# Two-stage transformer stack with mixed token mixers and conditioned feed-forward layers

A Trainium2 kernel in Tile, and a series of changes to it. Each change is traced through the code, then its result is given.

The kernel holds 256 rows as two 128-row tiles and sends them through four layers of `first_block`, each a feed-forward, a mixer and a second feed-forward, and then through `second_block`. The weights that `wload` fetches arrive by DMA in `raw` tiles, are split into a high and a low part on the Scalar and Vector engines, and meet the split, transposed activations in three matmuls per row tile and 128-row block of weights that accumulate in PSUM. Two generators run beside the layers: `ffn` advances `modulation`, which builds the `mods` columns mostly on the Vector engine, and `fill` advances `context_ffn` inside and after the mixers, which reads those columns. Both generators take slots from tags "ma" and "gate", with two slots each, and `finish` shares tag "ps" with the banks of `ffn`. Tracked reads and writes order the engines, and tiles of one tag take their slots in code order.

## The inputs

The reference program's inputs, by name, type and shape:

~~~text
x: float32 [1, 256, 1024]
ffn1_norm: float32 [4, 1024]
ffn1_w_gu: float32 [4, 1024, 5632]
ffn1_w_down: float32 [4, 2816, 1024]
mix_norm: float32 [4, 1024]
ffn2_norm: float32 [4, 1024]
ffn2_w_gu: float32 [4, 1024, 5632]
ffn2_w_down: float32 [4, 2816, 1024]
gdn_w_in: float32 [2, 1024, 4112]
gdn_conv: float32 [2, 4, 3072]
gdn_a_log: float32 [2, 8]
gdn_dt_bias: float32 [2, 8]
gdn_norm: float32 [2, 128]
gdn_w_out: float32 [2, 1024, 1024]
sb_w_in: float32 [1, 1024, 3072]
sb_w_out: float32 [1, 1024, 1024]
dsa_w_in: float32 [1, 1024, 744]
dsa_cq_norm: float32 [1, 384]
dsa_ckv_norm: float32 [1, 256]
dsa_kidx_norm: float32 [1, 64]
dsa_w_uq: float32 [1, 384, 1024]
dsa_w_qidx: float32 [1, 384, 512]
dsa_w_uk: float32 [1, 256, 768]
dsa_w_uv: float32 [1, 256, 1024]
dsa_w_out: float32 [1, 1024, 1024]
final_norm: float32 [1024]
c_2: float32 [1, 1024]
ctx_2: float32 [1, 256, 1024]
c_ctx_2: float32 [1024]
w_mod_2: float32 [2, 1024, 9216]
b_mod_2: float32 [2, 9216]
norm_g_2: float32 [2, 3, 1024]
ffn_w_in_2: float32 [2, 2, 1024, 5632]
ffn_w_out_2: float32 [2, 2, 2816, 1024]
mix_w_in_2: float32 [1, 1024, 3600]
na_rpb_2: float32 [1, 8, 15, 31]
ml_gate_b_2: float32 [1, 4, 2, 2]
ml_head_g_2: float32 [1, 4, 128]
mix_w_out_2: float32 [1, 1024, 1024]
sg_w_in_2: float32 [1, 1024, 4096]
sg_ln_g_2: float32 [1, 2048]
sg_ln_b_2: float32 [1, 2048]
sg_w_s_2: float32 [1, 8, 128, 128]
sg_b_s_2: float32 [1, 8, 128]
sg_w_out_2: float32 [1, 2048, 1024]
final_g_2: float32 [1024]
~~~

## The kernel

This version passes the check below. Parts that the changes do not touch are left out, as marked.

~~~python
import math
from contextlib import ExitStack, contextmanager
import numpy as np
import concourse.bacc as bacc
import concourse.bass as bass
import concourse.tile as tile
from concourse import bass_utils, mybir
F32 = mybir.dt.float32
F32R = mybir.dt.float32r
AF = mybir.ActivationFunctionType
ALU = mybir.AluOpType
AX = mybir.AxisListType
PSUM = bass.MemoryType.PSUM
D = 1024
NT = 2
FF = 2816
EPS = 1e-6
FILL = (1, 0, 1, 2, 4)
QUOTA = (2, 1, 1, 2)
NEG = -1e30
def units_of(rows, groups):
    out = []
    for cols in groups:
        width = sum(w for _, w in cols)
        nk = min(2 * (1024 // width), rows // 128)
        out.append([(k0, min(nk, rows // 128 - k0), cols)
                    for k0 in range(0, rows // 128, nk)])
    return out
def weave(main, other, every):
    n = 0
    for _ in main:
        n += 1
        if n % every == 0:
            next(other, None)
    for _ in other:
        pass
def skewed(n, *stages):
    for step in range(n + len(stages) - 1):
        for s in reversed(range(len(stages))):
            if 0 <= step - s < n:
                stages[s](step - s)
def window_bias(rpb):
    rows, width, kw = 4, 64, 16
    cols = np.arange(width)
    first = np.clip(cols - kw // 2, 0, width - kw)
    out = np.full((8, rows, width, rows, width), NEG, rpb.dtype)
    for i in range(rows):
        for a in range(rows):
            for q in range(width):
                ks = first[q] + np.arange(kw)
                out[:, i, q, a, ks] = rpb[:, a - i + 7, ks - q + kw - 1]
    return out.reshape(8, NT, 128, 256).transpose(1, 2, 0, 3)
class Weights:
    def __init__(self, net, name, array, groups):
        rows = array.shape[0]
        self.groups = units_of(rows, groups)
        n = sum(len(g) for g in self.groups)
        packed = np.zeros((n, 128, 2048), np.float32)
        i = 0
        self.first = []
        for g in self.groups:
            self.first.append(i)
            for k0, nk, cols in g:
                width = sum(w for _, w in cols)
                at = 0
                view = packed[i, :, :nk * width].reshape(128, nk, width)
                for c0, w in cols:
                    view[:, :, at:at + w] = array[k0 * 128:(k0 + nk) * 128, c0:c0 + w].reshape(
                        nk, 128, w).transpose(1, 0, 2)
                    at += w
                i += 1
        self.ap = net.input(name, packed)
class Net:
    def __init__(self, nc, inputs):
        self.nc = nc
        self.inputs = inputs
        self.arrays = {}
        self.n = self.quota = 0
        self.ticks = 6
        self.mods = {}
        self.fresh = False
        self.background = self.filler = iter(())
    def input(self, name, array):
        array = np.ascontiguousarray(array)
        self.arrays[name] = array
        return self.nc.dram_tensor(name, array.shape, mybir.dt.from_np(array.dtype),
                                   kind="ExternalInput").ap()
    def start(self, tc, ctx):
        self.tc = tc
        nc = self.nc
        pool = lambda name, bufs, **k: ctx.enter_context(tc.tile_pool(name=name, bufs=bufs, **k))
        self.cp = pool("consts", 1)
        self.rawp = pool("raw", 3)
        self.hip = pool("whi", 4)
        self.lop = pool("wlo", 4)
        self.p4 = pool("slot4", 17)
        self.p2 = pool("slot2", 10)
        self.p1 = pool("slot1", 15)
        self.sp = pool("small", 30)
        self.gp = pool("gates", 2)
        self.mp = pool("modacc", 2)
        self.acc = pool("acc", 4, space=PSUM)
        self.cx = pool("context", 6)
        self.ps = pool("ps", 4, space=PSUM)
        i = np.arange(128)
        part, free = i[:, None], i[None, :]
        blk = np.arange(32)
        tables = {
            "ident": part == free,
            "ones": np.ones((128, 128)),
            "le": part <= free,
            "lt": part < free,
            "gt": part > free,
            "ge": part >= free,
            "ident32": part % 32 == blk[None, :],
        }
        tables["after"] = (part < free) * NEG
        tables["before"] = (part > free) * NEG
        for b in (1, 2, 4, 8, 16):
            r, c = part % 32 // b, blk[None, :] // b
            tables[f"level{b}"] = (c % 2 == 1) & (r == c - 1)
        width = sum(v.shape[1] for v in tables.values())
        src = self.input("c_tables", np.concatenate([v.astype(np.float32) for v in tables.values()], 1))
        self.tables = self.cp.tile([128, width], F32, name="tables")
        nc.sync.dma_start(self.tables, src)
        at = 0
        for k, v in tables.items():
            setattr(self, k, self.tables[:, at:at + v.shape[1]])
            at += v.shape[1]
        self.mhalf = self.cp.tile([128, 1], F32, name="mhalf")
        nc.vector.memset(self.mhalf, -0.5)
    def t4(self, shape, name="a", dtype=F32):
        return self.p4.tile(shape, dtype, name=self.uid(name), tag="s4")
    def t2(self, shape, name="b", dtype=F32):
        return self.p2.tile(shape, dtype, name=self.uid(name), tag="s2")
    def t1(self, shape, name="c", dtype=F32):
        return self.p1.tile(shape, dtype, name=self.uid(name), tag="s1")
    def ts(self, n, name="s"):
        return self.sp.tile([128, n], F32, name=self.uid(name), tag="sm")
    def bank(self, shape=(128, 512), name="p"):
        return self.ps.tile(list(shape), F32, name=self.uid(name), tag="ps")
    def uid(self, s):
        self.n += 1
        return f"{s}_{self.n}"
    def wload(self, w, g, u0=0, u1=None):
        nc = self.nc
        out = []
        for j, (k0, nk, cols) in list(enumerate(w.groups[g]))[u0:u1]:
            width = sum(c for _, c in cols)
            n = nk * width
            raw = self.rawp.tile([128, 2048], F32, name=self.uid("raw"), tag="raw")
            nc.sync.dma_start(raw[:, :n], w.ap[w.first[g] + j][:, :n])
            step = -(-nk // 2)
            for a in range(0, nk, step):
                kn = min(step, nk - a)
                hi = self.hip.tile([128, kn, width], F32R, name=self.uid("wh"), tag="wh")
                lo = self.lop.tile([128, kn, width], F32R, name=self.uid("wl"), tag="wl")
                part = raw[:, a * width:(a + kn) * width].rearrange("p (k c) -> p k c", k=kn)
                nc.scalar.activation(hi, part, AF.Copy)
                nc.vector.tensor_sub(lo, part, hi)
                out.append((k0 + a, kn, hi, lo))
        return out
    def mm3(self, out, xh, xl, wh, wl, start, stop):
        t = self.nc.tensor
        t.matmul(out, xh, wh, start=start, stop=False)
        t.matmul(out, xh, wl, start=False, stop=False)
        t.matmul(out, xl, wh, start=False, stop=stop)
    def mmk(self, outs, xts, units, c0, c1, first=True, last=True, by_tile=False):
        if by_tile:
            for out, xt in zip(outs, xts):
                self.mmk([out], [xt], units, c0, c1, first, last)
            return
        for j, (k0, nk, hi, lo) in enumerate(units):
            for k in range(nk):
                for out, (xh, xl) in zip(outs, xts):
                    self.mm3(out, xh[:, k0 + k], xl[:, k0 + k], hi[:, k, c0:c1], lo[:, k, c0:c1],
                             first and j == 0 and k == 0,
                             last and j == len(units) - 1 and k == nk - 1)
    def rstd(self, x, n, eps=EPS):
        nc = self.nc
        ss, r = self.ts(1), self.ts(1)
        junk = self.t4([128, x.shape[-1]], "junk")
        nc.scalar.activation(junk, x, AF.Square, accum_out=ss)
        nc.vector.tensor_scalar(ss, ss, 1.0 / n, eps, op0=ALU.mult, op1=ALU.add)
        nc.gpsimd.tensor_tensor(r, ss, self.mhalf, op=ALU.pow)
        return r
    def parts(self, nk, name):
        make = self.t4 if nk > 4 else self.t2
        return make([128, nk, 128], name + "h", F32R), make([128, nk, 128], name + "l", F32R)
    def split(self, hi, lo, src):
        self.nc.scalar.activation(hi, src, AF.Copy)
        self.nc.vector.tensor_sub(lo, src, hi)
    def transposed(self, x, nk, gain=None, shift=None, name="xt", into=None):
        nc = self.nc
        hi, lo = into or self.parts(nk, name)
        for k0 in range(0, nk, 4):
            kn = min(4, nk - k0)
            pt = self.bank((128, 4, 128), "pt")
            for k in range(kn):
                nc.tensor.transpose(pt[:, k], x[:, (k0 + k) * 128:(k0 + k + 1) * 128], self.ident)
            if gain is None:
                self.split(hi[:, k0:k0 + kn], lo[:, k0:k0 + kn], pt[:, :kn])
                continue
            if shift is not None:
                full = self.t2([128, 4, 128], "xg")
            for k in range(kn):
                g = gain[:, k0 + k:k0 + k + 1]
                if shift is None:
                    nc.scalar.activation(hi[:, k0 + k], pt[:, k], AF.Copy, scale=g)
                    nc.vector.scalar_tensor_tensor(lo[:, k0 + k], pt[:, k], g, hi[:, k0 + k],
                                                   op0=ALU.mult, op1=ALU.subtract)
                else:
                    b = shift[:, k0 + k:k0 + k + 1]
                    nc.scalar.activation(hi[:, k0 + k], pt[:, k], AF.Identity, scale=g, bias=b)
                    nc.vector.tensor_scalar(full[:, k], pt[:, k], g, b, op0=ALU.mult, op1=ALU.add)
                    nc.vector.tensor_sub(lo[:, k0 + k], full[:, k], hi[:, k0 + k])
        return hi, lo
    def ffn(self, x, xts, rs, wgu, wdn, residual):
        nc = self.nc
        nch = 6
        acc = self.accs()
        hts = {}
        def chunk(c):
            for n in range(self.ticks if c else 0):
                if next(self.background, True) and c == 5:
                    break
            if c < 5:
                ug, uu = self.wload(wgu, 2 * c), self.wload(wgu, 2 * c + 1)
                width, g0, u0 = 512, 0, 0
            else:
                ug = uu = self.wload(wgu, 10)
                width, g0, u0 = 256, 0, 256
            sgs = []
            pgs = [self.bank() for _ in range(NT)]
            self.mmk(pgs, xts, ug, 0, 512, by_tile=c == 0)
            for t in range(NT):
                sg = self.t2([128, width], "sg")
                nc.scalar.activation(sg, pgs[t][:, :width], AF.Silu, scale=1.0 if rs is None else rs[t])
                sgs.append(sg)
            pus = [p[:, width:] for p in pgs]
            if c < 5:
                pus = [self.bank() for _ in range(NT)]
                self.mmk(pus, xts, uu, 0, 512)
            for t in range(NT):
                pu, sg = pus[t], sgs[t]
                h = self.t2([128, width], "h")
                if rs is None:
                    nc.vector.tensor_mul(h, pu, sg)
                else:
                    nc.vector.scalar_tensor_tensor(h, pu, rs[t], sg, op0=ALU.mult, op1=ALU.mult)
                hts[c, t] = self.transposed(h, width // 128, name="ht")
        def down(c, n, units, tiles=range(NT)):
            for j, (_, kn, hi, lo) in enumerate(units):
                for k in range(kn):
                    for t in tiles:
                        hh, hl = hts[c, t]
                        kt = kn * j + k
                        s = slice(512 * n, 512 * n + 512) if c == 5 else slice(0, 512)
                        self.mm3(acc[t][n], hh[:, kt], hl[:, kt], hi[:, k, s], lo[:, k, s],
                                 c == 0 and kt == 0, c == 5 and kt == 1)
        chunk(0)
        for c in range(1, nch):
            chunk(c)
            for n in range(2 if c < 5 else 1):
                down(c - 1, n, self.wload(wdn, 2 * (c - 1) + n))
        u4, u5 = self.wload(wdn, 9), self.wload(wdn, 10)
# ... lines 267 to 273 left out
    def accs(self):
        return [[self.acc.tile([128, 512], F32, name=self.uid("acc"), tag="acc") for _ in range(2)]
                for _ in range(NT)]
    def half(self, x, acc, t):
        xn = self.t4([128, D], "x")
        for n in range(2):
            s = slice(n * 512, n * 512 + 512)
            self.nc.vector.scalar_tensor_tensor(xn[:, s], acc[n], 0.5, x[:, s],
                                                op0=ALU.mult, op1=ALU.add)
        return xn
    def ffn_weights(self, name, gu, down):
        groups = []
        for c in range(5):
            groups += [[(512 * c, 512)], [(FF + 512 * c, 512)]]
        groups.append([(2560, 256), (FF + 2560, 256)])
        wgu = Weights(self, name + "_gu", gu, groups)
        wdn = DownWeights(self, name + "_dn", down)
        return wgu, wdn
    def cols(self, name, rows):
        a = np.concatenate([r.reshape(-1, 128) for r in rows], 0).T
        ap = self.input(name, a)
        t = self.cp.tile([128, a.shape[1]], F32, name=name)
        self.nc.sync.dma_start(t, ap)
        return t
    def rms_ffn(self, x, gain, wgu, wdn):
        xts = [self.transposed(x[t], 8, gain) for t in range(NT)]
        rs = [self.rstd(x[t], D) for t in range(NT)]
        return self.ffn(x, xts, rs, wgu, wdn, self.half)
# ... lines 302 to 309 left out
    def normed(self, x, gain):
        xts = [self.transposed(x[t], 8, gain) for t in range(NT)]
        rs = [self.rstd(x[t], D) for t in range(NT)]
        self.fresh = True
        return rs, xts
    def project(self, w, g, xts, use, tiles=range(NT)):
        units = self.wload(w, g)
        width = sum(c for _, c in w.groups[g][0][2])
        ps = [self.acc.tile([128, width], F32, name=self.uid("pj"), tag="acc") for _ in tiles]
# ... lines 319 to 322 left out
    def project_out(self, w, xts, x, residual):
        acc = self.accs()
        for n in range(2):
            last = len(w.groups[n])
            for u in range(0, last, 2):
                units = [(k0 % 8, *more) for k0, *more in self.wload(w, n, u, u + 2)]
                parts = [xt[u // 2] if isinstance(xt, list) else xt for xt in xts]
                self.mmk([a[n] for a in acc], parts, units, 0, 512, u == 0, u + 2 == last,
                         by_tile=n == 1 and u + 2 == last)
        return [residual(x[t], acc[t], t) for t in range(NT)]
    def full(self, x, acc, t):
        xn = self.t4([128, D], "x")
        for n in range(2):
            s = slice(n * 512, n * 512 + 512)
            self.nc.vector.tensor_add(xn[:, s], acc[n], x[:, s])
        return xn
    def halves(self, name, array):
        return Weights(self, name, array, [[(c, 512)] for c in range(0, array.shape[1], 512)])
    @contextmanager
    def table_of_log_and_exp(self, after):
        if self.log_exp is None and after is not None:
            with self.tc.issue_after(after.ins):
                self.log_exp = self.nc.scalar.preload_act_table_set("natural_log_exp_and_others")
        with self.tc.issue_after(self.log_exp.ins):
            yield
    def stick_breaking(self, x, gain, w_in, w_out):
        nc = self.nc
# ... lines 350 to 355 left out
            def use(t, p):
                nat = self.t2([128, 512], "nat")
                nc.scalar.activation(nat, p, AF.Copy, scale=rs[t])
                pt = self.bank((128, 4, 128), "pt")
                for h in range(4):
                    nc.tensor.transpose(pt[:, h], nat[:, h * 128:(h + 1) * 128], self.ident)
                nc.vector.tensor_scalar(dst[:, :, t * 128:(t + 1) * 128], pt, scale, None, op0=ALU.mult)
# ... lines 363 to 401 left out
        def values(g):
            def use(t, p):
                nc.scalar.activation(v[t][:, 4 * g:4 * g + 4].rearrange("p a b -> p (a b)"), p,
                                     AF.Copy, scale=rs[t])
            self.project(w_in, 4 + g, xts, use)
        for g in range(2):
            qt[g] = heads(g, 128 ** -0.5)
            kt[g] = heads(2 + g, 1.0)
            self.fill(FILL[3])
            skewed(4, lambda h: breaks(g, h), lambda h: weights(g, h))
        for g in range(2):
# ... lines 413 to 416 left out
    def gdn(self, x, gain, j):
        nc, inp = self.nc, self.inputs
        H = 8
# ... lines 420 to 429 left out
        def gates(t, p):
            nc.vector.tensor_scalar(ba[:, t], p, rs[t], None, op0=ALU.mult)
# ... lines 432 to 473 left out
            def use(t, p):
                nc.scalar.activation(nat[t], p, AF.Copy, scale=rs[t])
# ... lines 476 to 546 left out
        for g2 in range(2):
# ... lines 548 to 550 left out
            squares(g2, 1)
            self.fill(FILL[0])
            products(g2)
        vn = [self.t4([128, H, 128], "vn") for _ in range(NT)]
        zs = [self.t4([128, H, 128], "z") for _ in range(NT)]
        def rest():
            for g2 in range(2):
                ys = conv_group(4 + g2, e_last)
                yield
                for t in range(NT):
                    pt = self.bank((128, 4, 128), "pt")
                    for c in range(4):
                        nc.tensor.transpose(pt[:, c], ys[c // 2][:, c % 2, t * 128:(t + 1) * 128], self.ident)
                    nc.vector.tensor_mul(vn[t][:, 4 * g2:4 * g2 + 4], pt, inv_nk[
                        :, 8 * t + 4 * g2:8 * t + 4 * g2 + 4, None].to_broadcast([128, 4, 128]))
                yield
            for g2 in range(2):
                def use(t, p):
                    zt = zs[t][:, 4 * g2:4 * g2 + 4]
                    with self.tc.issue_after(e_last.ins):
                        nc.scalar.activation(flat(zt), p, AF.Silu, scale=rs[t])
                    nc.vector.tensor_mul(zt, zt, norm[:, None, :].to_broadcast([128, 4, 128]))
                self.project(w_in, 6 + g2, xts, use)
                yield
        weave(self.inverses(lt_), rest(), 2)
        self.fill(FILL[1])
        wide4 = lambda a: a[:, :, None].to_broadcast([128, 4, 128])
        state = self.t4([128, H, 128], "state")
# ... lines 579 to 581 left out
        for t in range(NT):
            for n in range(2):
                self.fill(FILL[2])
                hs = slice(4 * n, 4 * n + 4)
                rhs = vn[t]
# ... lines 587 to 633 left out
    def inverses(self, lts):
        nc = self.nc
        H = 8
# ... lines 637 to 639 left out
        def tiles(out, lhs, rhs):
            for h in range(H):
                for q in quads:
                    nc.tensor.matmul(out[q, h], lhs[q, h], rhs[q, h], start=True, stop=True)
        def flipped(u):
            t = small("t32")
            nc.vector.transpose(t.rearrange("p a b -> p (a b)"), u.rearrange("p a b -> p (a b)"))
            return t
# ... lines 648 to 654 left out
        for level in (1, 2, 4, 8, 16):
            mask = getattr(self, f"level{level}")
            for t, ld in enumerate(diag):
# ... lines 658 to 668 left out
                us[t] = new
                yield
        for lt, u32 in zip(lts, us):
            t32 = flipped(u32)
# ... lines 673 to 687 left out
            for c, q in enumerate(quads):
# ... lines 689 to 693 left out
                else:
                    nc.vector.tensor_scalar(u64[q, :, 32:], py[q, :, 32:], -1.0, None, op0=ALU.mult)
            yield
            lo, hi = slice(0, 64), slice(64, 128)
            px, py = self.bank((128, H, 64), "px"), self.bank((128, H, 64), "py")
# ... lines 699 to 708 left out
            nc.vector.tensor_scalar(u[lo, :, hi], py[lo], -1.0, None, op0=ALU.mult)
            yield
    def small_input(self, name, array, pool=None):
        ap = self.input(name, array)
        n = int(np.prod(array.shape[1:]))
        make = self.t1 if n <= 256 else self.t2 if n <= 512 else self.t4
        t = make(list(array.shape), name)
        self.nc.sync.dma_start(t, ap)
        return t
    def dsa(self, x, gain):
        nc, inp = self.nc, self.inputs
        H, TOPK = 8, 64
# ... lines 721 to 772 left out
        def queries(t, p):
            nc.scalar.activation(cq[t], p, AF.Copy, scale=rs[t])
            rq[t] = self.rstd(cq[t], 384)
            cqts[t] = self.transposed(cq[t], 3, gains[:, 0:3], name="cq")
# ... lines 777 to 790 left out
        def select(t):
# ... lines 792 to 794 left out
            for h in range(H):
# ... lines 796 to 805 left out
                if h % 4 == 3:
                    yield
            diag = score[:, n - 128:]
            nc.vector.tensor_add(diag, diag, self.after)
            other = self.t1([128, n], "score2")
            src, dst = score, other
            for _ in range(TOPK // 8):
# ... lines 813 to 815 left out
                src, dst = dst, src
            yield
            pen = keep[:, 0:128] if t == 0 else keep[:, 128:384]
            nc.vector.tensor_scalar(pen, src, -2e38, NEG, op0=ALU.is_gt, op1=ALU.mult)
            nc.vector.tensor_add(pen[:, n - 128:], pen[:, n - 128:], self.after)
        def qi_src(qi):
            c = self.t1([128, H, 16], "qis")
            nc.vector.tensor_copy(c, qi[:, :, :16])
            return c
# ... lines 825 to 829 left out
        def flip(nat, dst, t, s):
            pt = self.bank((128, 4, 128), "pt")
            for h in range(4):
                nc.tensor.transpose(pt[:, h], nat[:, h], self.ident)
            nc.scalar.activation(dst[:, :, t * 128:(t + 1) * 128], pt, AF.Copy, scale=s)
        def head_queries(g):
            def use(t, p):
                nat, src = self.t2([128, 4, 128], "qn"), self.t1([128, 4, 32], "qs")
                p = p.rearrange("p (a b) -> p a b", a=4)
                nc.scalar.activation(nat, p, AF.Copy, scale=rq[t])
                nc.vector.tensor_copy(src, nat[:, :, :32])
                rotate(nat, src, t, 16, 0)
                flip(nat, qt[g], t, scale)
            self.project(w_uq, g, cqts, use)
        def head_keys(g):
            def use(t, p):
                nat = self.t2([128, 4, 128], "kn")
                nc.scalar.activation(nat[:, :, 32:], p.rearrange("p (a b) -> p a b", a=4), AF.Copy, scale=rkv[t])
                nc.vector.tensor_copy(nat[:, :, :32], krope[:, t, None, :].to_broadcast([128, 4, 32]))
                flip(nat, kt[g], t, 1.0)
            self.project(w_uk, g, ckts, use)
        def head_values(g):
            def use(t, p):
                nc.scalar.activation(v[t][:, 4 * g:4 * g + 4].rearrange("p a b -> p (a b)"), p,
                                     AF.Copy, scale=rkv[t])
            self.project(w_uv, g, ckts, use)
# ... lines 856 to 869 left out
            nc.vector.reciprocal(d, d)
            for t in range(NT):
                c = slice(0, 128) if t == 0 else slice(128, 384)
                nc.vector.tensor_scalar(s[:, c], s[:, c], d[:, t:t + 1], None, op0=ALU.mult)
        def flips(h):
            s = probs[h]
            pt = self.bank((128, 3, 128), "pt")
            for k in range(3):
                nc.tensor.transpose(pt[:, k], s[:, k * 128:(k + 1) * 128], self.ident)
            probs[h] = self.t2([128, 3, 128], "p")
            nc.scalar.activation(probs[h], pt, AF.Copy)
        def attend(h):
            p = probs[h]
            o = self.bank((128, 256), "o")
            nc.tensor.matmul(o, v[0][:, h], p[:, 0:2].rearrange("p a b -> p (a b)"), start=True, stop=False)
            nc.tensor.matmul(o[:, 128:], v[1][:, h], p[:, 2], start=False, stop=True)
            for t in range(NT):
                hi, lo = ots[t]
                self.split(hi[:, h], lo[:, h], o[:, t * 128:(t + 1) * 128])
        def selections():
            for t in range(NT):
                yield from select(t)
        def heads():
            for make in (head_queries, head_keys, head_values):
                for g in range(2):
                    make(g)
                    yield
        weave(heads(), selections(), 1)
        self.fill(FILL[4])
        skewed(H, scores, flips, attend)
        return self.project_out(w_out, ots, x, self.full)
    def first_block(self, x):
        inp = self.inputs
        self.prepare()
        for i in range(4):
            kind, j = i % 3, i // 3
            gains = self.cols(f"gains{i}", [inp["ffn1_norm"][i], inp["mix_norm"][i], inp["ffn2_norm"][i]])
            before = self.ffn_weights(f"ffn1_{i}", inp["ffn1_w_gu"][i], inp["ffn1_w_down"][i])
            x = self.rms_ffn(x, gains[:, :8], *before)
            gain = gains[:, 8:16]
            self.quota, self.ticks = QUOTA[i], 5
            if kind == 0:
                x = self.gdn(x, gain, j)
            elif kind == 1:
                x = self.stick_breaking(x, gain, self.halves("sb_in", inp["sb_w_in"][j]),
                                        self.halves("sb_out", inp["sb_w_out"][j]))
            else:
                x = self.dsa(x, gain)
            while self.quota:
                self.fill()
            after = self.ffn_weights(f"ffn2_{i}", inp["ffn2_w_gu"][i], inp["ffn2_w_down"][i])
            x = self.rms_ffn(x, gains[:, 16:], *after)
        return self.final(x, "final_norm")
    def cols_input(self, name, array):
        ap = self.input(name, array)
        t = self.cp.tile(list(array.shape), F32, name=name)
        self.nc.sync.dma_start(t, ap)
        return t
    def modulation(self):
        nc, inp = self.nc, self.inputs
        yield True
        cond = self.cols_input("cond", np.concatenate(
            [inp["c_2"].reshape(8, 128).T, inp["c_ctx_2"].reshape(8, 128).T], 1))
        nc.scalar.activation(cond, cond, AF.Silu)
        for l in range(2):
            w = Weights(self, f"w_mod{l}", inp["w_mod_2"][l], [[(c, 512)] for c in range(0, 9216, 512)])
            b = self.cols_input(f"b_mod{l}", np.concatenate(
                [inp["b_mod_2"][l].reshape(72, 128).T, inp["norm_g_2"][l].reshape(24, 128).T], 1))
            terms = {0: 9, 1: 0 if l else 5}
            for m in terms:
                if terms[m]:
                    self.mods[l, m] = self.cp.tile([128, 72], F32, name=f"mod{l}{m}")
            sums = {}
            def finish(m, j, n):
                out = self.mods[l, m][:, 24 * j:24 * j + 8 * n]
                p = self.bank((128, 24))[:, :8 * n]
                for q in range(4):
                    nc.tensor.matmul(p[32 * q:32 * q + 32], self.ident32,
                                     sums[m].rearrange("p (c q) -> p q c", q=4)[:, q, :8 * n],
                                     start=True, stop=True)
                nc.vector.tensor_add(out, p, b[:, 24 * j:24 * j + 8 * n])
                s = out[:, 8:16]
                nc.vector.scalar_tensor_tensor(s, s, 1.0, b[:, 72 + 8 * j:80 + 8 * j],
                                               op0=ALU.add, op1=ALU.mult)
            for term in range(9):
                who = [m for m in terms if term < terms[m]]
                if term % 3 == 0:
                    for m in who:
                        sums[m] = self.mp.tile([128, 96], F32, name=self.uid("msum"), tag="ms", bufs=3)
                for n in range(2):
                    accs = [self.mp.tile([128, 512], F32, name=self.uid("ma"), tag="ma") for _ in who]
                    for u, (k0, nk, _) in enumerate(w.groups[2 * term + n]):
                        for a in range(0, nk, 2):
                            raw = self.gp.tile([128, 2, 512], F32, name=self.uid("mr"), tag="gate")
                            nc.sync.dma_start(raw, w.ap[w.first[2 * term + n] + u][
                                :, a * 512:a * 512 + 1024].rearrange("p (k c) -> p k c", k=2))
                            for m, acc in zip(who, accs):
                                for k in range(2):
                                    c = cond[:, 8 * m + k0 + a + k:8 * m + k0 + a + k + 1]
                                    if k0 + a + k == 0:
                                        nc.vector.tensor_scalar(acc, raw[:, k], c, None, op0=ALU.mult)
                                    else:
                                        nc.vector.scalar_tensor_tensor(acc, raw[:, k], c, acc,
                                                                       op0=ALU.mult, op1=ALU.add)
                            if k0 + a < 6:
                                yield False
                    for m, acc in zip(who, accs):
                        flip = self.mp.tile([128, 512], F32, name=self.uid("mf"), tag="mf", bufs=1)
                        nc.vector.transpose(flip, acc)
                        at = 16 * (term % 3 * 2 + n)
                        nc.vector.tensor_reduce(sums[m][:, at:at + 16],
                                                flip.rearrange("p (b j) -> p b j", j=32), axis=AX.X, op=ALU.add)
                    if n:
                        for m in who:
                            if term % 3 == 2 or term == terms[m] - 1:
                                finish(m, term // 3, term % 3 + 1)
                    yield True
    def gate_rows(self, l, m, j):
        nc = self.nc
        col = self.mods[l, m][:, 24 * j + 16:24 * j + 24]
        out = self.gp.tile([128, D], F32, name=self.uid("gate"), tag="gate")
        for n in range(2):
            d = self.t2([128, 4, 128], "dg")
            nc.vector.tensor_mul(d, self.ident[:, None, :].to_broadcast([128, 4, 128]),
                                 col[:, 4 * n:4 * n + 4, None].to_broadcast([128, 4, 128]))
            p = self.bank()
            nc.tensor.matmul(p, self.ones, d.rearrange("p a b -> p (a b)"), start=True, stop=True)
            nc.scalar.activation(out[:, 512 * n:512 * n + 512], p, AF.Copy, scale=1.0 if j == 1 else 0.5)
        return out
    def fill(self, n=1):
        for _ in range(n):
            if self.quota and next(self.filler, True):
                self.quota -= 1
    def context_ffn(self, wgu, wdn):
        nc = self.nc
        src = self.input("ctx", self.inputs["ctx_2"][0])
        def load(t):
            x = self.t4([128, D], "cx")
            nc.sync.dma_start(x, src[t * 128:(t + 1) * 128])
            return x
        part = lambda shape, dtype: self.cx.tile(shape, dtype, name=self.uid("cx"), tag="cx")
        xts = [(part([128, 8, 128], F32R), part([128, 8, 128], F32R)) for _ in range(NT)]
        self.modulated([load(t) for t in range(NT)], 0, 1, 0, xts)
        out = [part([128, D], F32) for _ in range(NT)]
        yield False
        def product(g):
            ps = [self.acc.tile([128, 512], F32, name=self.uid("cp"), tag="acc") for _ in range(NT)]
            self.mmk(ps, xts, self.wload(wgu, g), 0, 512)
            return ps
        for c in range(6):
            width = 512 if c < 5 else 256
            sgs = [self.mp.tile([128, width], F32, name=self.uid("cs"), tag="ma") for _ in range(NT)]
            ps = product(2 * c)
            for t in range(NT):
                nc.scalar.activation(sgs[t], ps[t][:, :width], AF.Silu)
            ps = [p[:, width:] for p in ps]
            if c < 5:
                yield False
                ps = product(2 * c + 1)
            hts = []
            for t in range(NT):
                nc.vector.tensor_mul(sgs[t], ps[t], sgs[t])
                ht = self.gp.tile([128, 2, width // 128, 128], F32R, name=self.uid("ch"), tag="gate")
                hts.append(self.transposed(sgs[t], width // 128, into=(ht[:, 0], ht[:, 1])))
            yield False
            units = None
            for n in range(2):
                if units is None or c < 5:
                    units = self.wload(wdn, 2 * c + n)
                ps = [self.acc.tile([128, 512], F32, name=self.uid("cd"), tag="acc") for _ in range(NT)]
                s = slice(512 * n, 512 * n + 512)
                for j, (_, kn, hi, lo) in enumerate(units):
                    for k in range(kn):
                        for t in range(NT):
                            hh, hl = hts[t]
                            kt = kn * j + k
                            w = s if c == 5 else slice(0, 512)
                            self.mm3(ps[t], hh[:, kt], hl[:, kt], hi[:, k, w], lo[:, k, w],
                                     kt == 0, kt == width // 128 - 1)
                for t in range(NT):
                    if c == 0:
                        nc.scalar.activation(out[t][:, s], ps[t], AF.Copy)
                    else:
                        nc.vector.tensor_add(out[t][:, s], ps[t], out[t][:, s])
                if c < 5:
                    yield n == 1
        gate = self.gate_rows(0, 1, 0)
        for t in range(NT):
            x = load(t)
            nc.vector.tensor_mul(out[t], out[t], gate)
            nc.vector.tensor_add(out[t], out[t], x)
        self.context = out
    def modulated(self, x, l, m, j, into=(None, None)):
        xts = []
        for t in range(NT):
            r = self.rstd(x[t], D)
            xs = self.t4([128, D], "xs")
            self.nc.vector.tensor_scalar(xs, x[t], r, None, op0=ALU.mult)
            mod = self.mods[l, m][:, 24 * j:24 * j + 16]
            xts.append(self.transposed(xs, 8, mod[:, 8:], mod[:, :8], into=into[t]))
        return xts
    def gated(self, l, m, j):
        gate = self.gate_rows(l, m, j)
        def residual(x, acc, t):
            xn = self.t4([128, D], "x")
            for n in range(2):
                s = slice(n * 512, n * 512 + 512)
                self.nc.vector.tensor_mul(xn[:, s], acc[n], gate[:, s])
                self.nc.vector.tensor_add(xn[:, s], xn[:, s], x[:, s])
            return xn
        return residual
    def modulated_ffn(self, x, l, m, j, weights):
        xts = self.modulated(x, l, m, j)
        return self.ffn(x, xts, None, *weights, self.gated(l, m, j))
    def prepare(self):
        inp = self.inputs
        self.fw = {(l, i): self.ffn_weights(f"ffn_2_{l}{i}", inp["ffn_w_in_2"][l, i], inp["ffn_w_out_2"][l, i])
                   for l in range(2) for i in range(2)}
        self.background = self.modulation()
        self.filler = self.context_ffn(*self.fw[0, 0])
    def second_block(self, x):
        nc, inp = self.nc, self.inputs
        fw = self.fw
        for rest in (self.background, self.filler):
            for _ in rest:
                pass
# ... lines 1096 to 1105 left out
    def final(self, x, name):
        nc = self.nc
        g = self.t4([128, D], "fg")
        nc.sync.dma_start(g, self.input(name + "_rows", np.broadcast_to(self.inputs[name], (128, D))))
        out = []
        for t in range(NT):
            r = self.rstd(x[t], D)
            o = self.t4([128, D], "x")
            nc.vector.scalar_tensor_tensor(o, x[t], r, g, op0=ALU.mult, op1=ALU.mult)
            out.append(o)
        return out
# ... lines 1117 to 1134 left out
        def activations(g):
            def use(t, p):
                nc.scalar.activation(uv[t][g // 2][:, 512 * (g % 2):512 * (g % 2) + 512], p, AF.Gelu_apprx_tanh)
            self.project(w_in, g, xts, use)
# ... lines 1139 to 1172 left out
    def even_weights(self):
        inp = self.inputs
        w = Weights(self, "mix_in", inp["mix_w_in_2"][0],
                    [[(c, 512)] for c in range(0, 3584, 512)] + [[(3584, 16)]])
        b = self.cols_input("ml_gate_b", np.broadcast_to(inp["ml_gate_b_2"][0].reshape(16), (128, 16)))
        return w, b
# ... lines 1179 to 1182 left out
        def use(t, p):
            nc.vector.tensor_add(g[:, t], p, b)
# ... lines 1185 to 1196 left out
    def even_context(self, xc, mw):
# ... lines 1198 to 1210 left out
        def values(t, p):
            nc.vector.memset(vb[t][:, :, 128:], 1.0)
            nc.scalar.activation(vb[t][:, :, :128], p.rearrange("p (a b) -> p a b", a=4), AF.Copy)
# ... lines 1214 to 1236 left out
        m0 = self.cp.tile([128, 8], F32, name="m0")
# ... lines 1238 to 1252 left out
    def flipped_heads(self, p, dst, t, scale):
        nc = self.nc
        nat = self.t2([128, 512], "nat")
        nc.scalar.activation(nat, p, AF.Copy, scale=scale)
        self.flip4(nat, dst, t)
    def flip4(self, nat, dst, t):
        pt = self.bank((128, 4, 128), "pt")
        for h in range(4):
            self.nc.tensor.transpose(pt[:, h], nat[:, h * 128:(h + 1) * 128], self.ident)
        self.nc.vector.tensor_copy(dst[:, :, t * 128:(t + 1) * 128], pt)
    def even_mixer(self, x, ctx, mw):
# ... lines 1264 to 1277 left out
        def out_gate(t, p):
            nc.scalar.activation(so[:, t], p, AF.Sigmoid)
            nc.vector.tensor_mul(so[:, t], so[:, t], head_g)
# ... lines 1281 to 1370 left out
        def flips(i):
            pt = self.bank((128, 3, 128), "pt")
            for k in range(3):
                nc.tensor.transpose(pt[:, k], prob[i][:, 128 * k:128 * k + 128], self.ident)
            prob[i] = self.t2([128, 3, 128], "pT")
            nc.scalar.activation(prob[i], pt, AF.Copy)
# ... lines 1377 to 1404 left out
        def projections():
            self.project(w, 0, xts, lambda t, p: self.flipped_heads(p, qa, t, 0.125))
            yield
            self.project(w, 1, xts, lambda t, p: self.flipped_heads(p, ka, t, 1.0))
            yield
            self.project(w, 2, xts, lambda t, p: nc.scalar.activation(va[:, t], p, AF.Copy))
            yield
        def memory():
            stages = (log_weights, weigh, flips, read)
            for step in range(8 + len(stages) - 1):
                for s in reversed(range(len(stages))):
                    if 0 <= step - s < 8:
                        stages[s](step - s)
                yield
        weave(memory(), projections(), 2)
        ots = [self.parts(8, "ot") for _ in range(NT)]
# ... lines 1421 to 1486 left out
def launch(inputs, program, out_shapes):
    nc = bacc.Bacc("TRN2", target_bir_lowering=False, num_devices=1)
    net = Net(nc, inputs)
    outs = [nc.dram_tensor(f"out_{i}", s, F32, kind="ExternalOutput").ap()
            for i, s in enumerate(out_shapes)]
    with tile.TileContext(nc) as tc, ExitStack() as ctx:
        net.start(tc, ctx)
        program(net, *outs)
    r = bass_utils.run_bass_kernel_spmd(nc, [net.arrays], core_ids=[0])
    return [r.results[0][f"out_{i}"] for i in range(len(out_shapes))]
def kernel(**inputs):
    inputs = {name: np.asarray(a) for name, a in inputs.items()}
    def program(net, out):
        x = net.load_x("x", inputs["x"][0])
        x = net.second_block(net.first_block(x))
        for t in range(NT):
            net.nc.sync.dma_start(out[0, t * 128:(t + 1) * 128], x[t])
    return launch(inputs, program, [(1, NT * 128, D)])[0]
~~~

## The check

Each version is built for the chip and then run in the instruction-level simulator with its race detector on. The run must end, and the outputs must be finite and agree with the reference within bounds. A version can fail by a data race (a PSUM bank conflict among them), a semaphore race, a deadlock, NaN or inf, wrong values, a read of memory that it has not written, or a refusal by the build. The simulator fills memory that was never written with NaN and refuses most reads of bytes that still belong to an earlier tile. Tile gives a tile its slot at its first write; tiles of one tag take their slots in the order in which the code first writes them, while other ready work may be reordered; a deadlock over slots is found when the kernel is built.

## Change 1, to the kernel above

~~~diff
--- before.py
+++ after.py
@@ -16,7 +16,6 @@
 FF = 2816
 EPS = 1e-6
 FILL = (1, 0, 1, 2, 4)
-QUOTA = (2, 1, 1, 2)
 NEG = -1e30
 def units_of(rows, groups):
     out = []
@@ -75,8 +74,7 @@
         self.nc = nc
         self.inputs = inputs
         self.arrays = {}
-        self.n = self.quota = 0
-        self.ticks = 6
+        self.n = 0
         self.mods = {}
         self.fresh = False
         self.background = self.filler = iter(())
@@ -221,7 +219,7 @@
         acc = self.accs()
         hts = {}
         def chunk(c):
-            for n in range(self.ticks if c else 0):
+            for n in range(5 if c else 0):
                 if next(self.background, True) and c == 5:
                     break
             if c < 5:
@@ -907,7 +905,6 @@
             before = self.ffn_weights(f"ffn1_{i}", inp["ffn1_w_gu"][i], inp["ffn1_w_down"][i])
             x = self.rms_ffn(x, gains[:, :8], *before)
             gain = gains[:, 8:16]
-            self.quota, self.ticks = QUOTA[i], 5
             if kind == 0:
                 x = self.gdn(x, gain, j)
             elif kind == 1:
@@ -915,8 +912,6 @@
                                         self.halves("sb_out", inp["sb_w_out"][j]))
             else:
                 x = self.dsa(x, gain)
-            while self.quota:
-                self.fill()
             after = self.ffn_weights(f"ffn2_{i}", inp["ffn2_w_gu"][i], inp["ffn2_w_down"][i])
             x = self.rms_ffn(x, gains[:, 16:], *after)
         return self.final(x, "final_norm")
@@ -998,8 +993,7 @@
         return out
     def fill(self, n=1):
         for _ in range(n):
-            if self.quota and next(self.filler, True):
-                self.quota -= 1
+            next(self.filler, None)
     def context_ffn(self, wgu, wdn):
         nc = self.nc
         src = self.input("ctx", self.inputs["ctx_2"][0])
@@ -1011,7 +1005,7 @@
         xts = [(part([128, 8, 128], F32R), part([128, 8, 128], F32R)) for _ in range(NT)]
         self.modulated([load(t) for t in range(NT)], 0, 1, 0, xts)
         out = [part([128, D], F32) for _ in range(NT)]
-        yield False
+        yield
         def product(g):
             ps = [self.acc.tile([128, 512], F32, name=self.uid("cp"), tag="acc") for _ in range(NT)]
             self.mmk(ps, xts, self.wload(wgu, g), 0, 512)
@@ -1024,14 +1018,14 @@
                 nc.scalar.activation(sgs[t], ps[t][:, :width], AF.Silu)
             ps = [p[:, width:] for p in ps]
             if c < 5:
-                yield False
+                yield
                 ps = product(2 * c + 1)
             hts = []
             for t in range(NT):
                 nc.vector.tensor_mul(sgs[t], ps[t], sgs[t])
                 ht = self.gp.tile([128, 2, width // 128, 128], F32R, name=self.uid("ch"), tag="gate")
                 hts.append(self.transposed(sgs[t], width // 128, into=(ht[:, 0], ht[:, 1])))
-            yield False
+            yield
             units = None
             for n in range(2):
                 if units is None or c < 5:
@@ -1052,7 +1046,7 @@
                     else:
                         nc.vector.tensor_add(out[t][:, s], ps[t], out[t][:, s])
                 if c < 5:
-                    yield n == 1
+                    yield
         gate = self.gate_rows(0, 1, 0)
         for t in range(NT):
             x = load(t)
~~~

The change removes the quota and the loop that spends it, lets `fill` advance `context_ffn` unconditionally, and fixes the `modulation` advances per `ffn` chunk at five. Two things are to be checked: whether `context_ffn` is suspended with no `sgs` tile still holding an `ma` slot whenever `ffn` resumes `modulation`, and whether `finish` has written `mods[0, 1]` before `modulated` in `context_ffn` reads it.

`gdn` calls `fill` twice with `FILL[0]` = 1 and four times with `FILL[2]` = 1. Each call is now one `next`: one reaches the first `yield`, four finish chunk 0, and the sixth stops chunk 1 after its Silu. Both "ma" slots then belong to `sgs`, last read behind `product(2 * c + 1)` in a later `fill`. `modulation` has finished five column groups, so the next `ffn` opens the sixth, whose `accs` need those slots.

Without them `sums` stays incomplete and `finish` cannot write its `self.bank((128, 24))`. `pgs` follows it in tag "ps", so `ug` keeps all four "wh" slots, `uu` gets none, and no later `wload` proceeds, that of `product(2 * c + 1)` included. The circle is closed.

The first `ffn` made twenty-one advances, one for the opening `yield True` and four per group. `finish` needs the sixth group, so `modulated` reads `mods[0, 1]` unwritten. That second fault needs a run to show; the deadlock already stops the build.

Verdict: it deadlocks.

Result: the version deadlocked.

~~~text
DeadlockException: Deadlock detected!
Tile mr_784_4518 (needed by I-4519, InstDMACopy from kernel.py::959) is waiting for a slot of tag 'gate' of pool 'gates' (bufs=2); all of that tag's slots are held by mr_782_4506, mr_783_4512.
Tile ma_780_4504 (needed by I-4508, InstTensorScalarPtr from kernel.py::965) is waiting for a slot of tag 'ma' of pool 'modacc' (bufs=2); all of that tag's slots are held by cs_671_3970, cs_672_3971.
Tile wh_806_4582 (needed by I-4584, InstActivation from kernel.py::157) is waiting for a slot of tag 'wh' of pool 'whi' (bufs=4); all of that tag's slots are held by wh_796_4562, wh_798_4566, wh_801_4572, wh_803_4576.
[cut]
~~~

## Change 2, to the kernel above

~~~diff
--- before.py
+++ after.py
@@ -907,7 +907,6 @@
             before = self.ffn_weights(f"ffn1_{i}", inp["ffn1_w_gu"][i], inp["ffn1_w_down"][i])
             x = self.rms_ffn(x, gains[:, :8], *before)
             gain = gains[:, 8:16]
-            self.quota, self.ticks = QUOTA[i], 5
             if kind == 0:
                 x = self.gdn(x, gain, j)
             elif kind == 1:
@@ -915,8 +914,6 @@
                                         self.halves("sb_out", inp["sb_w_out"][j]))
             else:
                 x = self.dsa(x, gain)
-            while self.quota:
-                self.fill()
             after = self.ffn_weights(f"ffn2_{i}", inp["ffn2_w_gu"][i], inp["ffn2_w_down"][i])
             x = self.rms_ffn(x, gains[:, 16:], *after)
         return self.final(x, "final_norm")
~~~

The change stops `first_block` from setting `quota` and `ticks` and removes the loop that spends the quota, so both keep their initial values. Two things are to be checked: whether `mods[0, 1]` is written and every `ma` slot is free of `modulation` when `context_ffn` is first advanced, and whether `self.context` is assigned before the second block reads it.

`__init__` sets `self.n = self.quota = 0`, and `fill` tests `if self.quota and next(self.filler, True)`, so the test ends before `next`. `context_ffn` is first advanced in `second_block` by `for rest in (self.background, self.filler)`, where `background` is drained first. By then every group has passed `nc.vector.transpose(flip, acc)`, which frees its `accs`. `finish` at `term` 2 has written columns 0 to 24 of `mods[0, 1]`; `modulated` reads 0 to 16 and `gate_rows` 16 to 24. Within `context_ffn` each chunk takes two `sgs` for two "ma" slots and two `ht` for two "gate" slots, and reads them out before the next chunk. The first place holds.

Draining `filler` runs the generator to its last statement, `self.context = out`. `kernel` calls `net.second_block(net.first_block(x))`, and `first_block` has created both generators through `self.prepare()`. The draining loop stands ahead of the rest of `second_block`, so the assignment precedes any read there. The second place holds too.

Verdict: it passes the check.

Result: the version passed the check.

## Change 3, on top of change 2

~~~diff
--- before.py
+++ after.py
@@ -907,6 +907,7 @@
             before = self.ffn_weights(f"ffn1_{i}", inp["ffn1_w_gu"][i], inp["ffn1_w_down"][i])
             x = self.rms_ffn(x, gains[:, :8], *before)
             gain = gains[:, 8:16]
+            self.quota, self.ticks = QUOTA[i], 5
             if kind == 0:
                 x = self.gdn(x, gain, j)
             elif kind == 1:
~~~

The change again sets `quota` and `ticks` before each mixer, without the loop that spends the remaining quota after it. Two things are to be checked: whether `mods[0, 1]` is fully written when the first `fill` starts `context_ffn`, and whether `context_ffn` is suspended with no `sgs` or `ht` tile holding an `ma` or `gate` slot when the next `ffn` resumes `modulation`.

The first `ffn` runs before the restored line, with `ticks` at 6. Chunks 1 to 4 make 24 advances: the opening `yield True`, five groups of four, and three pieces of the sixth. Chunk 5 gets True at once and breaks, with `finish` at `term` 2 done. Columns 0 to 24 of `mods[0, 1]` are written, all that `modulated` and `gate_rows` read here. This place holds.

`gdn` makes six fills. The fifth returns True and leaves `quota` at 1; the sixth stops chunk 1 after its Silu. No `ht` is held, but `sgs` holds both "ma" slots until `product(2 * c + 1)` in a later mixer. The next `ffn` opens group seven, whose `accs` wait for them.

Its sixteenth advance, at the start of chunk 4, ends group ten and calls `finish` for `term` 4. Without `sums` that bank stays unwritten, and chunk 4's `pgs` follow it in tag "ps". `ug` keeps four "wh" slots, `uu` waits, and so does every later `wload`, `product(2 * c + 1)` included. Nothing frees `sgs`.

Verdict: it deadlocks.

Result: the version deadlocked.

~~~text
DeadlockException: Deadlock detected!
Tile mr_796_4566 (needed by I-4567, InstDMACopy from kernel.py::962) is waiting for a slot of tag 'gate' of pool 'gates' (bufs=2); all of that tag's slots are held by mr_794_4554, mr_795_4560.
Tile ma_792_4552 (needed by I-4556, InstTensorScalarPtr from kernel.py::968) is waiting for a slot of tag 'ma' of pool 'modacc' (bufs=2); all of that tag's slots are held by cs_681_4016, cs_682_4017.
Tile wh_974_5431 (needed by I-5433, InstActivation from kernel.py::159) is waiting for a slot of tag 'wh' of pool 'whi' (bufs=4); all of that tag's slots are held by wh_964_5411, wh_966_5415, wh_969_5421, wh_971_5425.
[cut]
~~~

## Change 4, to the kernel above

~~~diff
--- before.py
+++ after.py
@@ -971,19 +971,16 @@
                                     else:
                                         nc.vector.scalar_tensor_tensor(acc, raw[:, k], c, acc,
                                                                        op0=ALU.mult, op1=ALU.add)
-                            if k0 + a < 6:
-                                yield False
+                            yield
                     for m, acc in zip(who, accs):
                         flip = self.mp.tile([128, 512], F32, name=self.uid("mf"), tag="mf", bufs=1)
                         nc.vector.transpose(flip, acc)
                         at = 16 * (term % 3 * 2 + n)
                         nc.vector.tensor_reduce(sums[m][:, at:at + 16],
                                                 flip.rearrange("p (b j) -> p b j", j=32), axis=AX.X, op=ALU.add)
-                    if n:
-                        for m in who:
-                            if term % 3 == 2 or term == terms[m] - 1:
-                                finish(m, term // 3, term % 3 + 1)
-                    yield True
+                for m in who:
+                    if term % 3 == 2 or term == terms[m] - 1:
+                        finish(m, term // 3, term % 3 + 1)
     def gate_rows(self, l, m, j):
         nc = self.nc
         col = self.mods[l, m][:, 24 * j + 16:24 * j + 24]
~~~

The change makes `modulation` yield None after every weight piece, drops the yield at the end of each column group, and moves the `finish` calls behind the loop over `n`. Two things are to be checked: whether `finish` runs only after both halves of `sums` are written, and whether `modulation` is suspended with no `accs` tile holding an `ma` slot when `fill` advances `context_ffn`.

For each `n` the `tensor_reduce` writes sixteen columns of `sums[m]` from `at = 16 * (term % 3 * 2 + n)`. `finish` now follows the loop over `n`, so both halves precede its matmuls in the code and the tracked dependency orders them. This place holds.

Apart from the opening `yield True`, every `yield` now stands behind a piece and ahead of `nc.vector.transpose(flip, acc)`. None is falsy, so chunk 5 of the first `ffn` does not break, and that `ffn` makes five times six advances: the opening `yield True` and 29 pieces. Seven groups take 28; the last is the first piece of group eight. Its two `accs` hold both "ma" slots, with three pieces to come in the next `ffn`.

In `gdn` the second `fill` writes `sgs` and needs those slots. The next piece needs `raw` in tag "gate", where the `ht` tiles of `context_ffn` come first in code order, and `ht` is made from `sgs`. So `sgs` waits for `accs`, `accs` for `raw`, `raw` for `ht`, and `ht` for `sgs`.

Verdict: it deadlocks.

Result: the version deadlocked.

~~~text
DeadlockException: Deadlock detected!
Tile cs_493_2540 (needed by I-2612, InstActivation from kernel.py::1021) is waiting for a slot of tag 'ma' of pool 'modacc' (bufs=2); all of that tag's slots are held by ma_293_1527, ma_294_1528.
Tile wh_699_4064 (needed by I-4066, InstActivation from kernel.py::159) is waiting for a slot of tag 'wh' of pool 'whi' (bufs=4); all of that tag's slots are held by wh_673_3940, wh_675_3944, wh_683_3996, wh_685_4000.
Tile raw_734_4222 (needed by I-4223, InstDMACopy from kernel.py::152) is waiting for a slot of tag 'raw' of pool 'raw' (bufs=3); all of that tag's slots are held by raw_698_4062, raw_703_4072, raw_729_4212.
If the tiles on a line above must be live at the same time, raise bufs= for their tag or give some of them another tag.
[cut]
~~~

## Change 5, to the kernel above

~~~diff
--- before.py
+++ after.py
@@ -1024,14 +1024,14 @@
                 nc.scalar.activation(sgs[t], ps[t][:, :width], AF.Silu)
             ps = [p[:, width:] for p in ps]
             if c < 5:
-                yield False
+                yield
                 ps = product(2 * c + 1)
             hts = []
             for t in range(NT):
                 nc.vector.tensor_mul(sgs[t], ps[t], sgs[t])
                 ht = self.gp.tile([128, 2, width // 128, 128], F32R, name=self.uid("ch"), tag="gate")
                 hts.append(self.transposed(sgs[t], width // 128, into=(ht[:, 0], ht[:, 1])))
-            yield False
+            yield
             units = None
             for n in range(2):
                 if units is None or c < 5:
@@ -1052,7 +1052,7 @@
                     else:
                         nc.vector.tensor_add(out[t][:, s], ps[t], out[t][:, s])
                 if c < 5:
-                    yield n == 1
+                    yield
         gate = self.gate_rows(0, 1, 0)
         for t in range(NT):
             x = load(t)
~~~

The change makes all yields of `context_ffn` after the first return None, so `fill` lowers the quota only once the generator is exhausted. Two things are to be checked: whether the `while self.quota` loop ends with no `ma` or `gate` slot left held by `context_ffn`, and whether all columns of `mods[0, 1]` that `modulated` and `gate_rows` read are written by then.

`context_ffn` has 22 yields: the first, four in each of chunks 0 to 4, and one in chunk 5. All return False or None, so `quota` stays at 2 through the six fills of `gdn`. The `while self.quota` loop goes on; call 23 exhausts the generator, the default True lowers `quota` to 1, and call 24 lowers it to 0. Each chunk's `sgs` is last read by `transposed` and each `ht` by `mm3`, while the tile of `gate_rows` is last read by `tensor_mul`. All these reads are traced before the next `ffn`, so no slot stays held. In later mixers the exhausted generator returns True at once, and `quota` again reaches 0.

The first `ffn` has `ticks` at 6: 24 advances in chunks 1 to 4 and one in chunk 5, which returns True. One is the opening `yield True`, and 24 are six groups. The sixth calls `finish` at `term` 2, writing columns 0 to 24. `modulated` reads 0 to 16 and `gate_rows` 16 to 24, and `accs` is already transposed.

Verdict: it passes the check.

Result: the version passed the check.

## Change 6, to the kernel above

~~~diff
--- before.py
+++ after.py
@@ -221,7 +221,7 @@
         acc = self.accs()
         hts = {}
         def chunk(c):
-            for n in range(self.ticks if c else 0):
+            for n in range(5 if c else 0):
                 if next(self.background, True) and c == 5:
                     break
             if c < 5:
~~~

The change replaces `self.ticks` in `chunk` with a constant five, so the first `ffn` also advances `background` at most five times per chunk. Two things are to be checked: whether `finish` has written `mods[0, 1]` by the end of that first `ffn`, before `context_ffn` reads it, and whether `modulation` is suspended with no `accs` tile holding an `ma` slot when `fill` runs.

In the first `ffn` chunks 1 to 4 now make twenty advances: the opening `yield True`, four groups of four, and three pieces of the fifth. The next advance, in chunk 5, ends the fifth group with True, and the loop breaks. That group is `term` 2 with `n` 0, so `if n:` skips `finish`; the write of `mods[0, 1]` belongs to the sixth group, in the next `ffn`. Between them `gdn` makes its first `fill`. `modulated` slices columns 0 to 16 of `mods[0, 1]`, and `transposed` uses them as `scale=g, bias=b`. In the code the read precedes every write of these columns, and a later write is held behind an earlier read, so reordering cannot help.

At that break `modulation` stands at `yield True`, behind `nc.vector.transpose(flip, acc)`. Both "ma" slots are free for `sgs`, and the quota stops `context_ffn` at a chunk's end. The second place holds, so slots do not stop the build. The simulated run then reads columns of `mods[0, 1]` that were never written.

Verdict: it reads memory that it has not written, or goes out of bounds.

Result: the version read memory that it had not written, or went out of bounds.

~~~text
RuntimeError: Attempt to read data for sbuf tensor mod01_348 (id: 52) accessed memory that's uninitialized
~~~

## Change 7, on top of change 5

~~~diff
--- before.py
+++ after.py
@@ -16,7 +16,6 @@
 FF = 2816
 EPS = 1e-6
 FILL = (1, 0, 1, 2, 4)
-QUOTA = (2, 1, 1, 2)
 NEG = -1e30
 def units_of(rows, groups):
     out = []
@@ -75,8 +74,7 @@
         self.nc = nc
         self.inputs = inputs
         self.arrays = {}
-        self.n = self.quota = 0
-        self.ticks = 6
+        self.n = 0
         self.mods = {}
         self.fresh = False
         self.background = self.filler = iter(())
@@ -221,9 +219,9 @@
         acc = self.accs()
         hts = {}
         def chunk(c):
-            for n in range(self.ticks if c else 0):
-                if next(self.background, True) and c == 5:
-                    break
+            if c:
+                for _ in range(5):
+                    next(self.background, None)
             if c < 5:
                 ug, uu = self.wload(wgu, 2 * c), self.wload(wgu, 2 * c + 1)
                 width, g0, u0 = 512, 0, 0
@@ -907,7 +905,6 @@
             before = self.ffn_weights(f"ffn1_{i}", inp["ffn1_w_gu"][i], inp["ffn1_w_down"][i])
             x = self.rms_ffn(x, gains[:, :8], *before)
             gain = gains[:, 8:16]
-            self.quota, self.ticks = QUOTA[i], 5
             if kind == 0:
                 x = self.gdn(x, gain, j)
             elif kind == 1:
@@ -915,8 +912,6 @@
                                         self.halves("sb_out", inp["sb_w_out"][j]))
             else:
                 x = self.dsa(x, gain)
-            while self.quota:
-                self.fill()
             after = self.ffn_weights(f"ffn2_{i}", inp["ffn2_w_gu"][i], inp["ffn2_w_down"][i])
             x = self.rms_ffn(x, gains[:, 16:], *after)
         return self.final(x, "final_norm")
@@ -927,10 +922,10 @@
         return t
     def modulation(self):
         nc, inp = self.nc, self.inputs
-        yield True
         cond = self.cols_input("cond", np.concatenate(
             [inp["c_2"].reshape(8, 128).T, inp["c_ctx_2"].reshape(8, 128).T], 1))
         nc.scalar.activation(cond, cond, AF.Silu)
+        yield
         for l in range(2):
             w = Weights(self, f"w_mod{l}", inp["w_mod_2"][l], [[(c, 512)] for c in range(0, 9216, 512)])
             b = self.cols_input(f"b_mod{l}", np.concatenate(
@@ -971,19 +966,16 @@
                                     else:
                                         nc.vector.scalar_tensor_tensor(acc, raw[:, k], c, acc,
                                                                        op0=ALU.mult, op1=ALU.add)
-                            if k0 + a < 6:
-                                yield False
+                            yield
                     for m, acc in zip(who, accs):
                         flip = self.mp.tile([128, 512], F32, name=self.uid("mf"), tag="mf", bufs=1)
                         nc.vector.transpose(flip, acc)
                         at = 16 * (term % 3 * 2 + n)
                         nc.vector.tensor_reduce(sums[m][:, at:at + 16],
                                                 flip.rearrange("p (b j) -> p b j", j=32), axis=AX.X, op=ALU.add)
-                    if n:
-                        for m in who:
-                            if term % 3 == 2 or term == terms[m] - 1:
-                                finish(m, term // 3, term % 3 + 1)
-                    yield True
+                for m in who:
+                    if term % 3 == 2 or term == terms[m] - 1:
+                        finish(m, term // 3, term % 3 + 1)
     def gate_rows(self, l, m, j):
         nc = self.nc
         col = self.mods[l, m][:, 24 * j + 16:24 * j + 24]
@@ -998,8 +990,7 @@
         return out
     def fill(self, n=1):
         for _ in range(n):
-            if self.quota and next(self.filler, True):
-                self.quota -= 1
+            next(self.filler, None)
     def context_ffn(self, wgu, wdn):
         nc = self.nc
         src = self.input("ctx", self.inputs["ctx_2"][0])
@@ -1011,7 +1002,7 @@
         xts = [(part([128, 8, 128], F32R), part([128, 8, 128], F32R)) for _ in range(NT)]
         self.modulated([load(t) for t in range(NT)], 0, 1, 0, xts)
         out = [part([128, D], F32) for _ in range(NT)]
-        yield False
+        yield
         def product(g):
             ps = [self.acc.tile([128, 512], F32, name=self.uid("cp"), tag="acc") for _ in range(NT)]
             self.mmk(ps, xts, self.wload(wgu, g), 0, 512)
~~~

The change removes the quota, makes `fill` and `ffn` advance their generators a fixed number of times, and leaves `modulation` one plain yield per weight piece. Two things are to be checked: whether five advances per chunk carry `modulation` through the `finish` of `mods[0, 1]` before `context_ffn` reads it, and whether neither generator is suspended holding `ma` slots that the other needs.

The first `ffn` makes 25 advances: the opening `yield` and 24 pieces, which fill six groups. The last `yield` stands ahead of the sixth group's transpose and of `finish`, so `modulated` reads `mods[0, 1]` unwritten. That fault needs a run to show; slots are settled at build.

The sixth group's `accs` lack only `nc.vector.transpose(flip, acc)`, which needs tag "mf" alone and may move ahead, so `sgs` gets its "ma" slots. `gdn` makes six fills: one to the first `yield`, four for chunk 0, and one that stops chunk 1 after its Silu. `sgs` now holds both slots until `product(2 * c + 1)` in a later mixer.

The next `ffn` opens group seven, whose `accs` wait. At the start of chunk 4 its advances reach `finish` for `term` 4, which lacks `sums`, so its bank stays unwritten. Chunk 4's `pgs` follow in tag "ps"; `ug` keeps four "wh" slots, `uu` waits, and every later `wload` too, `product(2 * c + 1)` included. `sgs` is never freed.

Verdict: it deadlocks.

Result: the version deadlocked.

~~~text
DeadlockException: Deadlock detected!
Tile mr_796_4566 (needed by I-4567, InstDMACopy from kernel.py::959) is waiting for a slot of tag 'gate' of pool 'gates' (bufs=2); all of that tag's slots are held by mr_794_4554, mr_795_4560.
Tile ma_792_4552 (needed by I-4556, InstTensorScalarPtr from kernel.py::965) is waiting for a slot of tag 'ma' of pool 'modacc' (bufs=2); all of that tag's slots are held by cs_677_3996, cs_678_3997.
Tile wh_973_5428 (needed by I-5430, InstActivation from kernel.py::157) is waiting for a slot of tag 'wh' of pool 'whi' (bufs=4); all of that tag's slots are held by wh_963_5408, wh_965_5412, wh_968_5418, wh_970_5422.
[cut]
~~~
